# A change to a kernel

A Trainium2 kernel in Tile for eight cores. Each change is traced through the code before it is run; then its result is given, and at the end why.

## The inputs

From the reference program:

~~~python
D_MODEL = 1024
BATCH = 1
SEQ = 2048
DEPTH = 1
PLE_DIM = 256
MIX_WIDTH = D_MODEL
HEAD_DIM = 64
ATT_WIDTH = MIX_WIDTH // 2
N_ATT_HEADS = ATT_WIDTH // HEAD_DIM
SG_WIDTH = MIX_WIDTH - ATT_WIDTH
N_SG_GROUPS = 8
SG_GROUP_DIM = SG_WIDTH // N_SG_GROUPS
CHUNK = 128
Q_BLOCK = 128
D_FF = 4 * D_MODEL
IN_PROJ_WIDTH = 3 * ATT_WIDTH + N_ATT_HEADS + 2 * SG_WIDTH
EPS = 1e-6
kernel_name = "hybrid_fox_gmlp_sandwich_ple"
_drawn_inputs = setup_float32
def setup_float32(seed: int = 0) -> dict:
    key = jax.random.key(0)
    ks = jax.random.split(key, 24)
    n = jax.random.normal
    f32 = jnp.float32
    def gain(k, shape):
        return 1.0 + 0.05 * n(k, shape, f32)
    x = n(ks[0], (BATCH, SEQ, D_MODEL), f32)
    p = n(ks[1], (DEPTH, BATCH, SEQ, PLE_DIM), f32)
    w_in = n(ks[2], (DEPTH, D_MODEL, IN_PROJ_WIDTH), f32) * D_MODEL ** -0.5
    f_bias = (jnp.linspace(1.0, 5.0, N_ATT_HEADS, dtype=f32)[None, :]
              + 0.1 * n(ks[3], (DEPTH, N_ATT_HEADS), f32))
    sg_ln_g = gain(ks[4], (DEPTH, SG_WIDTH))
    sg_ln_b = 0.02 * n(ks[5], (DEPTH, SG_WIDTH), f32)
    sg_w = n(ks[6], (DEPTH, N_SG_GROUPS, CHUNK, CHUNK), f32) * CHUNK ** -0.5
    sg_b = 1.0 + 0.02 * n(ks[7], (DEPTH, N_SG_GROUPS, CHUNK), f32)
    att_out_g = gain(ks[8], (DEPTH, ATT_WIDTH))
    sg_out_g = gain(ks[9], (DEPTH, SG_WIDTH))
    w_out = n(ks[10], (DEPTH, MIX_WIDTH, D_MODEL), f32) * MIX_WIDTH ** -0.5
    pre_mix_g = gain(ks[11], (DEPTH, D_MODEL))
    post_mix_g = gain(ks[12], (DEPTH, D_MODEL))
    pre_ffn_g = gain(ks[13], (DEPTH, D_MODEL))
    post_ffn_g = gain(ks[14], (DEPTH, D_MODEL))
    w_ff1 = n(ks[15], (DEPTH, D_MODEL, D_FF), f32) * D_MODEL ** -0.5
    w_ff2 = n(ks[16], (DEPTH, D_FF, D_MODEL), f32) * D_FF ** -0.5
    ple_w = n(ks[17], (DEPTH, PLE_DIM, D_MODEL), f32) * PLE_DIM ** -0.5
    ple_gate_w = n(ks[18], (DEPTH, D_MODEL, D_MODEL), f32) * D_MODEL ** -0.5
    ple_gate_b = 0.02 * n(ks[19], (DEPTH, D_MODEL), f32)
    return {"x": x, "p": p, "w_in": w_in, "f_bias": f_bias,
            "sg_ln_g": sg_ln_g, "sg_ln_b": sg_ln_b, "sg_w": sg_w, "sg_b": sg_b,
            "att_out_g": att_out_g, "sg_out_g": sg_out_g, "w_out": w_out,
            "pre_mix_g": pre_mix_g, "post_mix_g": post_mix_g,
            "pre_ffn_g": pre_ffn_g, "post_ffn_g": post_ffn_g,
            "w_ff1": w_ff1, "w_ff2": w_ff2,
            "ple_w": ple_w, "ple_gate_w": ple_gate_w, "ple_gate_b": ple_gate_b}
def setup_float32(seed=0):
    import zlib
    import numpy as np
    out = dict(_drawn_inputs(seed))
    spreads = {}
    factors = {'sg_ln_g': 25.573, 'sg_ln_b': 59.997, 'sg_b': 45.445, 'ple_gate_b': 29.08}
    for name, (base, spread) in spreads.items():
        noise = np.random.default_rng([zlib.crc32(name.encode()), seed]).standard_normal(out[name].shape)
        drawn = base * np.exp(spread * noise) if base else spread * noise
        out[name] = __import__('jax').numpy.asarray(drawn.astype(out[name].dtype))
    for name, factor in factors.items():
        out[name] = (out[name] * factor).astype(out[name].dtype)
    return out
def setup_inputs():
    return {k: jnp.asarray(v).astype(jnp.bfloat16) for k, v in setup_float32(0).items()}
~~~

## The kernel

This version passes the check below.

~~~python
import numpy as np
from concourse import bass, mybir
from concourse.libnrt import PhysicalAddress, get_dma_mask_from_physical, logical_to_physical_core_id
BF = mybir.dt.bfloat16
F32 = mybir.dt.float32
AF = mybir.ActivationFunctionType
ALU = mybir.AluOpType
AX = mybir.AxisListType
GROUP = [list(range(8))]
EPS = 1e-6
NORM_MAX = 192.0
DECAY_HI = 56.0
DECAY_LO = 25.0
def input_shard_spec():
    return {}
def kernel(tc, ins, outs):
    nc = tc.nc
    pool_cm = tc.sbuf_pool(name="sb", bufs=1)
    pool = pool_cm.__enter__()
    psum_cm = tc.psum_pool(name="ps", bufs=1)
    psum = psum_cm.__enter__()
    E = mybir.EngineType
    ms = tc.manual_schedule(engines={E.PE, E.Activation, E.SP, E.DVE, E.Pool})
    def T(name, shape, dt, off, bufs=1):
        return pool.tile(shape, dt, name=name, tag=name, offset=off, bufs=bufs)
    O_WOUT, O_FF1, O_GATE, O_PLEW, O_BC = 0, 16384, 81920, 98304, 102400
    O_MISC, O_X, O_PLEV, O_H, O_A, O_B = 110592, 115200, 119296, 123392, 131584, 172672
    wout = T("wout", [128, 8, 1024], BF, O_WOUT)
    wff1 = T("wff1", [128, 8, 4096], BF, O_FF1)
    plew = T("plew", [128, 2, 1024], BF, O_PLEW)
    pmg = T("pmg", [128, 1024], BF, O_BC)
    pfg = T("pfg", [128, 1024], BF, O_BC + 2048)
    gbb = T("gbb", [128, 1024], BF, O_BC + 4096)
    lng = T("lng", [128, 512], BF, O_BC + 6144)
    lnb = T("lnb", [128, 512], BF, O_BC + 7168)
    mo = [O_MISC]
    def M(name, shape, dt):
        n = int(np.prod(shape[1:])) * (2 if dt == BF else 4)
        n = (n + 31) // 32 * 32
        t = T(name, shape, dt, mo[0])
        mo[0] += n
        assert mo[0] <= O_X, mo[0]
        return t
    ident = M("ident", [128, 128], BF)
    tri = M("tri", [128, 128], F32)
    onesf = M("onesf", [128, 128], F32)
    halff = M("halff", [128, 128], F32)
    cols = M("cols", [128, 32], BF)
    fbias = M("fbias", [128, 8], BF)
    e0 = M("e0", [128, 128], BF)
    st = M("st", [128, 64], F32)
    p_t = M("p_t", [128, 2, 256], BF)
    pT = M("pT", [128, 2, 2, 128], BF)
    x = T("x", [128, 2, 1024], BF, O_X)
    plev = T("plev", [128, 2, 1024], BF, O_PLEV)
    aT = T("aT", [128, 8, 256], BF, O_H)
    qk_send = T("qk_send", [128, 8, 256], BF, O_H + 4096)
    w_in = T("w_in", [128, 8, 2568], BF, O_A)
    G = O_GATE
    vf_send_f = T("vf_send", [128, 8, 68], F32, G)
    vf_send = vf_send_f[:].bitcast(BF)
    u_t = T("u_t", [128, 2, 512], BF, G + 2176)
    vg_t = T("vg_t", [128, 2, 512], BF, G + 4224)
    sgw = T("sgw", [128, 8, 128], BF, G + 6272)
    sgwT = T("sgwT", [128, 8, 128], BF, G + 8320)
    ysg = T("ysg", [128, 2, 512], BF, G + 10368)
    ysT = T("ysT", [128, 4, 256], BF, G + 12416)
    gpre, gffn, sgb, gato, gsgo = (cols[:, 0:8], cols[:, 8:16], cols[:, 16:24], cols[:, 24:28], cols[:, 28:32])
    y_send = [T("y_send0", [128, 8, 64], BF, G + 14464), T("y_send1", [128, 8, 64], BF, G)]
    qk_all = T("qk_all", [128, 8, 256], BF, O_B)
    vf_all_f = T("vf_all", [128, 8, 68], F32, O_B + 4096)
    vf_all = vf_all_f[:].bitcast(BF)
    qk2 = T("qk2", [128, 8, 256], BF, O_B + 6272)
    W = T("W", [128, 16, 16], F32, O_B + 10368)
    y_rcv = [T("y_rcv0", [128, 8, 64], BF, O_B + 11392), T("y_rcv1", [128, 8, 64], BF, O_B + 12416)]
    O_V = O_B + 13440
    vps, vo = [], O_V
    for b in range(16):
        if b == 14:
            vo = O_A + 32768
        vps.append(T("vp%d" % b, [128, b + 1, 65], BF, vo))
        vo += ((b + 1) * 130 + 31) // 32 * 32
    NP = 4
    O_P = O_V + 14016
    O_AS = O_P + 2048 * NP
    aTn = T("aTn", [128, 8, 256], BF, O_P)
    ms.__enter__()
    pid = nc.scalar.partition_id()
    loads = []
    def after(d, other):
        tc.add_manual_dep(d.ins, other.ins.name,
                          mybir.DependencyInfo(mybir.DependencyClass.Sync, mybir.DependencyReason.DATA),
                          reason="pace")
    def load(out, in_, lag=2, hold=None):
        d = nc.sync.dma_start(out=out, in_=in_)
        if len(loads) >= lag:
            after(d, loads[-lag])
        if hold is not None:
            after(d, hold)
        loads.append(d)
        return d
    win_src = ins["w_in"][0].rearrange("(k p) c -> p k c", p=128)
    def load_win(c0, c1, k0=0, k1=8, lag=2):
        load(w_in[:, k0:k1, c0:c1], win_src[:, k0:k1, c0:c1], lag=lag)
    for t in range(2):
        nc.scalar.dma_start(out=x[:, t, :], in_=ins["x"][0, bass.ds(pid * 128 + t * 1024, 128), :])
    rows1 = T("rows1", [8, 128], BF, O_V + 6400)
    rows2 = T("rows2", [24, 128], BF, O_V + 6656)
    nc.sync.dma_start(out=rows1[:], in_=ins["pre_mix_g"][0].rearrange("(k p) -> k p", p=128))
    load_win(1024, 1544, 0, 2)
    nc.sync.dma_start(out=fbias[:], in_=ins["f_bias"][0:1, :].broadcast_to([128, 8]))
    nc.sync.dma_start(out=rows2[0:8, :], in_=ins["pre_ffn_g"][0].rearrange("(k p) -> k p", p=128))
    nc.sync.dma_start(out=rows2[8:16, :], in_=ins["sg_b"][0])
    for k in (2, 4, 6):
        load_win(1024, 1544, k, k + 2, lag=9)
    nc.sync.dma_start(out=rows2[16:20, :], in_=ins["att_out_g"][0].rearrange("(k p) -> k p", p=128))
    nc.sync.dma_start(out=rows2[20:24, :], in_=ins["sg_out_g"][0].rearrange("(k p) -> k p", p=128))
    for c0 in (2056, 1544):
        for k2 in range(2):
            load_win(c0, c0 + 512, 4 * k2, 4 * k2 + 4, lag=3)
    load_win(0, 256, lag=3)
    load_win(512, 768, lag=3)
    nc.sync.dma_start(out=sgw[:], in_=ins["sg_w"][0].rearrange("g t s -> t g s"))
    for tl, nm, n in ((lng, "sg_ln_g", 512), (lnb, "sg_ln_b", 512)):
        nc.sync.dma_start(out=tl[:], in_=ins[nm][0:1, :].broadcast_to([128, n]))
    load_win(256, 512, lag=3)
    load_win(768, 1024, lag=3)
    pid_s = nc.sync.partition_id()
    for t in range(2):
        nc.sync.dma_start(out=p_t[:, t, :], in_=ins["p"][0, 0, bass.ds(pid_s * 128 + t * 1024, 128), :])
    load(plew[:], ins["ple_w"][0].rearrange("(k p) c -> p k c", p=128))
    wout_src = ins["w_out"][0].rearrange("(k p) c -> p k c", p=128)
    for c in (2, 3, 0, 1):
        load(wout[:, 2 * c:2 * c + 2, :], wout_src[:, 2 * c:2 * c + 2, :])
    load(pmg[:], ins["post_mix_g"][0:1, :].broadcast_to([128, 1024]))
    ff1_src = ins["w_ff1"][0].rearrange("(k p) c -> p k c", p=128)
    for c in range(2):
        load(wff1[:, :, c * 256:(c + 1) * 256], ff1_src[:, :, c * 256:(c + 1) * 256])
    nc.gpsimd.memset(ident[:], 0.0)
    nc.gpsimd.affine_select(out=ident[:], in_=ident[:], pattern=[[-1, 128]], compare_op=ALU.not_equal, fill=1.0, base=0, channel_multiplier=1)
    mhalf = st[:, 60:61]
    nc.gpsimd.memset(mhalf, -0.5)
    nc.gpsimd.memset(vf_send, 1.0)
    nc.gpsimd.memset(onesf[:], 1.0)
    def rstd(dst, src):
        nc.gpsimd.tensor_scalar(out=dst, in0=src, scalar1=EPS, scalar2=None, op0=ALU.add)
        nc.gpsimd.tensor_tensor(out=dst, in0=dst, in1=mhalf, op=ALU.pow)
    def sumsq(out, in_, n, acc):
        nc.vector.scalar_tensor_tensor(out=out, in0=in_, scalar=1.0 / n, in1=in_, op0=ALU.mult, op1=ALU.mult, accum_out=acc)
    def psg(name):
        return psum.tile([128, 512], F32, name=name, tag="g", bufs=2)
    def psgb(name, k):
        return psum.tile([128, k, 128], BF, name=name, tag="g", bufs=2)
    def psS(name):
        return psum.tile([128, 2, 512], F32, name=name, tag="S", bufs=2)
    junk0 = T("junk0", [128, 1024], BF, O_V + 4096)
    rx = st[:, 2:4]
    zz = T("zz", [128, 512], BF, O_V + 9216)
    blk = M("blk", [128, 2], BF)
    fg = M("fg", [128, 8], F32)
    fgi = M("fgi", [128, 2], mybir.dt.int32)
    nc.vector.memset(zz[:], 0.0)
    wm = psS("wm")
    def warm(n):
        for i in range(n):
            nc.tensor.matmul(wm[:, 0, :], zz[:, 0:128], zz[:], start=True, stop=True)
    warm(8)
    pr = psum.tile([128, 8], BF, name="pr", tag="acc0", bufs=1)
    nc.tensor.transpose(pr[:], rows1[:], ident[0:8, 0:8])
    nc.vector.tensor_copy(cols[:, 0:8], pr[:])
    for t in range(2):
        nc.scalar.activation(junk0[:], x[:, t, :], AF.Square, scale=1.0 / 32.0, accum_out=st[:, t:t + 1])
        rstd(rx[:, t:t + 1], st[:, t:t + 1])
        for k2 in range(2):
            pt = psgb("pt", 4)
            for k in range(4):
                kk = 4 * k2 + k
                nc.tensor.transpose(pt[:, k, :], x[:, t, kk * 128:(kk + 1) * 128], ident[:])
            nc.vector.tensor_tensor(out=aT[:, 4 * k2:4 * k2 + 4, t * 128:(t + 1) * 128], in0=pt[:],
                                    in1=gpre[:, 4 * k2:4 * k2 + 4].unsqueeze(2).broadcast_to([128, 4, 128]), op=ALU.mult)
            warm(2)
    nc.gpsimd.memset(halff[:], 1.0)
    nc.gpsimd.affine_select(out=halff[:], in_=halff[:], pattern=[[0, 128]], compare_op=ALU.is_ge, fill=0.0, base=31, channel_multiplier=-1)
    nc.gpsimd.affine_select(out=tri[:], in_=onesf[:], pattern=[[1, 128]], compare_op=ALU.is_ge, fill=0.0, base=0, channel_multiplier=-1)
    nc.gpsimd.memset(blk[:], 0.0)
    nc.gpsimd.memset(blk[0:64, 0:1], 1.0)
    nc.gpsimd.memset(blk[64:128, 1:2], 1.0)
    nc.gpsimd.memset(e0[:], 0.0)
    nc.gpsimd.memset(e0[0:1, :], 1.0)
    pf = psum.tile([128, 2, 8], F32, name="pf", tag="acc0", bufs=1)
    fl = st[:, 16:32].rearrange("p (t h) -> p t h", t=2)
    fe = st[:, 32:48].rearrange("p (t h) -> p t h", t=2)
    def v_proj(t):
        pv = psg("pv")
        for k in range(8):
            nc.tensor.matmul(pv[:], aT[:, k, t * 128:(t + 1) * 128], w_in[:, k, 1024:1536], start=k == 0, stop=k == 7)
        return pv
    def v_evict(t, pv):
        nc.vector.tensor_scalar(out=vf_send[:, :, t * 66:t * 66 + 64], in0=pv[:].rearrange("p (h d) -> p h d", h=8),
                                scalar1=rx[:, t:t + 1], scalar2=None, op0=ALU.mult)
    rbc = T("rbc", [128, 256], F32, O_V + 7168)
    prb = psum.tile([128, 256], F32, name="prb", tag="acc1", bufs=1)
    dgs = [T("dg%d" % t, [128, 128], F32, O_V + 8192 + 512 * t) for t in range(2)]
    pv0 = v_proj(0)
    for t in range(2):
        for k in range(8):
            nc.tensor.matmul(pf[:, t, :], aT[:, k, t * 128:(t + 1) * 128], w_in[:, k, 1536:1544], start=k == 0, stop=k == 7)
    pv1 = v_proj(1)
    for t in range(2):
        nc.vector.tensor_scalar(out=dgs[t][:], in0=ident[:], scalar1=rx[:, t:t + 1], scalar2=None, op0=ALU.mult)
    v_evict(0, pv0)
    for t in range(2):
        nc.vector.scalar_tensor_tensor(out=fl[:, t, :], in0=pf[:, t, :], scalar=rx[:, t:t + 1], in1=fbias[:], op0=ALU.mult, op1=ALU.add)
    nc.vector.scalar_tensor_tensor(out=fe, in0=fl, scalar=-1.0, in1=fl, op0=ALU.mult, op1=ALU.max)
    nc.scalar.activation(fe, fe, AF.Exp, scale=-1.0)
    nc.scalar.activation(fe, fe, AF.Ln, bias=1.0)
    v_evict(1, pv1)
    for t in range(2):
        nc.tensor.matmul(prb[:, t * 128:(t + 1) * 128], onesf[:], dgs[t][:], start=True, stop=True)
    nc.vector.tensor_copy(rbc[:], prb[:])
    lfs = vf_send_f[:, :, 66:68]
    nc.vector.scalar_tensor_tensor(out=lfs.rearrange("p h t -> p t h"), in0=fl, scalar=0.0, in1=fe, op0=ALU.min, op1=ALU.subtract)
    with tc.collective(replica_groups=GROUP, shared_outs=[vf_all_f[:]], sems=1, stream="vf") as cc:
        (recv,) = cc.sems
        cc.remote_dma_broadcast_einops(vf_all_f[:], vf_send_f[:], remote_sem=recv, rearrange="R p S t -> S p R t")
        cc.wait_inc(recv, 16, acquire=[vf_all_f[:]])
    for k2 in range(4):
        nc.vector.tensor_tensor(out=aTn[:, 2 * k2:2 * k2 + 2, :], in0=aT[:, 2 * k2:2 * k2 + 2, :], in1=rbc[:].unsqueeze(1).broadcast_to([128, 2, 256]), op=ALU.mult)
    def sg_weights():
        pr2 = psum.tile([128, 24], BF, name="pr2", tag="acc1", bufs=1)
        nc.tensor.transpose(pr2[:], rows2[:], ident[0:24, 0:24])
        nc.vector.tensor_copy(cols[:, 8:32], pr2[:])
        pw = psgb("pw", 8)
        for g in range(8):
            nc.tensor.transpose(pw[:, g, :], sgw[:, g, :], ident[:])
        nc.vector.tensor_copy(sgwT[:], pw[:])
        nc.gpsimd.affine_select(out=sgwT[:], in_=sgwT[:], pattern=[[0, 8], [1, 128]], compare_op=ALU.is_ge, fill=0.0, base=0, channel_multiplier=-1)
    def uv(c, dst, t):
        pu = psg("pu")
        for k in range(8):
            nc.tensor.matmul(pu[:], aT[:, k, t * 128:(t + 1) * 128], w_in[:, k, c:c + 512], start=k == 0, stop=k == 7)
        act = nc.scalar.activation(dst[:, t, :], pu[:], AF.Gelu_apprx_tanh, scale=rx[:, t:t + 1])
        return act
    bsts = [T("bst%d" % t, [128, 8], F32, O_V + 6144 + 64 * t) for t in range(2)]
    def ln_a(t):
        nc.vector.bn_stats(out=bsts[t][:, 0:6], in_=vg_t[:, t, :])
        nc.vector.bn_aggr(out=bsts[t][:, 6:8], in_=bsts[t][:, 0:6])
        rstd(bsts[t][:, 7:8], bsts[t][:, 7:8])
    def ln_b(t):
        bst = bsts[t]
        nc.vector.tensor_scalar(out=vg_t[:, t, :], in0=vg_t[:, t, :], scalar1=bst[:, 6:7], scalar2=bst[:, 7:8], op0=ALU.subtract, op1=ALU.mult)
        nc.vector.tensor_tensor(out=vg_t[:, t, :], in0=vg_t[:, t, :], in1=lng[:], op=ALU.mult)
        nc.vector.tensor_tensor(out=vg_t[:, t, :], in0=vg_t[:, t, :], in1=lnb[:], op=ALU.add)
    def sg_mix(t):
        pm = psg("pm")
        for g in range(8):
            nc.tensor.matmul(pm[:, g * 64:(g + 1) * 64], sgwT[:, g, :], vg_t[:, t, g * 64:(g + 1) * 64], start=True, stop=True)
        ys3 = ysg[:, t, :].rearrange("p (g d) -> p g d", g=8)
        nc.vector.tensor_tensor(out=ys3, in0=pm[:].rearrange("p (g d) -> p g d", g=8), in1=sgb.unsqueeze(2).broadcast_to([128, 8, 64]), op=ALU.add)
        nc.vector.tensor_tensor(out=ysg[:, t, :], in0=ysg[:, t, :], in1=u_t[:, t, :], op=ALU.mult)
    def sg_norm(t):
        if t == 0:
            sumsq(u_t[:, t, :], ysg[:, t, :], 512, st[:, 4 + t:5 + t])
        else:
            nc.scalar.activation(u_t[:, t, :], ysg[:, t, :], AF.Square, scale=float(512 ** -0.5), accum_out=st[:, 4 + t:5 + t])
        rstd(st[:, 6 + t:7 + t], st[:, 4 + t:5 + t])
    def sg_scale(t):
        nc.vector.tensor_scalar(out=ysg[:, t, :], in0=ysg[:, t, :], scalar1=st[:, 6 + t:7 + t], scalar2=None, op0=ALU.mult)
    pys = {}
    def sg_transpose_mm(t):
        pys[t] = psgb("py", 4)
        for k in range(4):
            nc.tensor.transpose(pys[t][:, k, :], ysg[:, t, k * 128:(k + 1) * 128], ident[:])
    def sg_transpose_ev(t):
        nc.vector.tensor_tensor(out=ysT[:, :, t * 128:(t + 1) * 128], in0=pys[t][:], in1=gsgo.unsqueeze(2).broadcast_to([128, 4, 128]), op=ALU.mult)
    def ple_t(t):
        pp = psgb("pp", 2)
        for k in range(2):
            nc.tensor.transpose(pp[:, k, :], p_t[:, t, k * 128:(k + 1) * 128], ident[:])
        nc.vector.tensor_copy(pT[:, t, :, :], pp[:])
    def ple_m(t, big):
        for n in range(2):
            for k in range(2):
                nc.tensor.matmul(big[n], pT[:, t, k, :], plew[:, k, n * 512:(n + 1) * 512], start=k == 0, stop=k == 1)
            nc.scalar.copy(plev[:, t, n * 512:(n + 1) * 512], big[n])
    def qk_proj():
        for mt in range(4):
            for w in range(2):
                pq = psg("pq")
                for k in range(8):
                    nc.tensor.matmul(pq[:, 0:256], w_in[:, k, w * 512 + mt * 128:w * 512 + mt * 128 + 128], aTn[:, k, :], start=k == 0, stop=k == 7)
                for hh in range(2):
                    hs = slice(hh * 64, hh * 64 + 64)
                    eng = nc.vector.tensor_copy if w == 0 and mt != 2 else nc.scalar.copy
                    eng(qk_send[w * 64:w * 64 + 64, mt * 2 + hh, :], pq[hs, 0:256])
            yield mt
    cw = T("cw", [128, 5, 16], F32, O_AS + 1088)
    def cumulative():
        nc.vector.tensor_copy(cw[:, 0, :].rearrange("p (t r) -> p r t", t=2), vf_all_f[:, :, 66:68])
        pc = psum.tile([128, 3, 16], F32, name="pc", tag="acc0", bufs=1)
        for i, m in enumerate((tri, onesf, halff)):
            nc.tensor.matmul(pc[:, i, :], m[:], cw[:, 0, :], start=True, stop=True)
        nc.vector.tensor_copy(cw[:, 2:5, :], pc[:])
        nc.vector.tensor_tensor_scan(out=cw[:, 1, :], data0=cw[:, 3, :], data1=cw[:, 3, :], initial=0.0, op0=ALU.add, op1=ALU.bypass)
        nc.vector.tensor_tensor(out=cw[:, 1, :], in0=cw[:, 1, :], in1=cw[:, 3, :], op=ALU.subtract)
        nc.vector.tensor_tensor(out=cw[:, 2, :], in0=cw[:, 2, :], in1=cw[:, 1, :], op=ALU.add)
        nc.vector.tensor_tensor(out=cw[:, 4, :], in0=cw[:, 4, :], in1=cw[:, 1, :], op=ALU.add)
        nc.vector.tensor_tensor(out=W[:], in0=cw[:, 4, :].unsqueeze(2).broadcast_to([128, 16, 16]), in1=cw[:, 2, :].unsqueeze(1).broadcast_to([128, 16, 16]), op=ALU.subtract)
        nc.vector.tensor_scalar(out=W[:], in0=W[:], scalar1=DECAY_HI, scalar2=None, op0=ALU.min)
        dd, ok = cw[:, 0, :], cw[:, 1, :]
        nc.vector.tensor_tensor(out=dd, in0=cw[:, 2, :], in1=cw[:, 4, :], op=ALU.subtract)
        nc.vector.tensor_scalar(out=ok, in0=dd, scalar1=-DECAY_HI, scalar2=None, op0=ALU.is_ge)
        nc.vector.scalar_tensor_tensor(out=ok, in0=dd, scalar=DECAY_LO, in1=ok, op0=ALU.is_le, op1=ALU.mult)
        nc.vector.tensor_reduce(out=fg[:, 4:6], in_=ok.rearrange("p (t r) -> p t r", t=2), axis=AX.X, op=ALU.min)
    sq = T("sq", [128, 2, 8, 128], BF, O_P)
    sc = fg[:, 0:2]
    def flag_a(t):
        ts = slice(t * 128, (t + 1) * 128)
        if t == 0:
            nc.vector.tensor_tensor(out=sq[:, t, :, :], in0=qk_all[:, :, ts], in1=qk_all[:, :, ts], op=ALU.mult)
        else:
            nc.scalar.activation(sq[:, t, :, :], qk_all[:, :, ts], AF.Square)
    def flag_n(t):
        pn = psum.tile([128, 16], F32, name="pn", tag="acc0", bufs=1) if t == 0 else psg("pn")
        for r in range(8):
            nc.tensor.matmul(pn[:, 2 * r:2 * r + 2], sq[:, t, r, :], blk[:], start=True, stop=True)
        return pn
    def flag_b(t, pn):
        nc.vector.tensor_reduce(out=fg[:, 2:3], in_=pn[:, 0:16], axis=AX.X, op=ALU.max)
        nc.vector.scalar_tensor_tensor(out=fg[:, 3:4], in0=fg[:, 2:3], scalar=NORM_MAX, in1=fg[:, 4 + t:5 + t], op0=ALU.is_le, op1=ALU.mult)
        pk = psum.tile([128, 1], F32, name="pk", tag="acc1", bufs=1) if t == 0 else psg("pk")
        nc.tensor.matmul(pk[:, 0:1], onesf[:], fg[:, 3:4], start=True, stop=True)
        return pk
    def flag_c(t, pk):
        if t == 0:
            nc.vector.tensor_scalar(out=sc[:, 0:1], in0=pk[:, 0:1], scalar1=127.5, scalar2=0.125, op0=ALU.is_ge, op1=ALU.mult)
        else:
            nc.vector.scalar_tensor_tensor(out=sc[:, 1:2], in0=pk[:, 0:1], scalar=127.5, in1=sc[:, 0:1], op0=ALU.is_ge, op1=ALU.mult)
            nc.vector.tensor_scalar(out=fgi[:], in0=sc, scalar1=8.0, scalar2=None, op0=ALU.mult)
    def make_vp(b):
        eng = nc.gpsimd if b >= 5 and b % 2 else nc.vector
        for t in range(2):
            n = min(8, b + 1 - 8 * t)
            if n > 0:
                eng.tensor_tensor(out=vps[b][:, 8 * t:8 * t + n, :], in0=vf_all[:, 0:n, t * 66:t * 66 + 65],
                                  in1=W[:, b, 8 * t:8 * t + n].unsqueeze(2).broadcast_to([128, n, 65]), op=ALU.mult)
    uv(2056, vg_t, 0)
    uv(2056, vg_t, 1)
    ln_a(0)
    uv(1544, u_t, 0)
    sg_weights()
    ln_a(1)
    for mt in qk_proj():
        if mt == 0:
            ln_b(0)
            ln_b(1)
        if mt == 1:
            cumulative()
    with tc.collective(replica_groups=GROUP, shared_outs=[qk_all[:]], sems=1, stream="qk") as cc:
        (recv,) = cc.sems
        cc.remote_dma_broadcast_einops(qk_all[:], qk_send[:], remote_sem=recv, rearrange="R p S t -> S p R t")
        cc.wait_inc(recv, 16, acquire=[qk_all[:]])
    sg_mix(0)
    sg_norm(0)
    hold_qk = uv(1544, u_t, 1)
    nc.scalar.activation(W[:], W[:], AF.Exp)
    ple_t(0)
    ple_t(1)
    sg_mix(1)
    sg_norm(1)
    ple_m(0, [psS("pl")[:, 0, :] for n in range(2)])
    make_vp(0)
    qk_ev = qk_all[:].rearrange("p (r two) t -> p r two t", two=2)
    qk2_ev = qk2[:].rearrange("p (r two) t -> p r two t", two=2)
    qk3 = T("qk3", [128, 4, 128], BF, G + 4224)
    def raw_copies():
        nc.vector.tensor_copy(qk3[64:128, :, :], qk_all[0:64, 0:4, 0:128])
        nc.vector.tensor_copy(qk3[0:64, 0:2, :], qk_ev[64:128, 0:2, 0, 0:128])
    def qk_copies(t):
        ts = slice(t * 128, (t + 1) * 128)
        kw = dict(scalar2=8.0, op0=ALU.mult, op1=ALU.mult)
        hi, lo = sc[64:128, t:t + 1], sc[0:64, t:t + 1]
        nc.vector.tensor_scalar(out=qk2[64:128, :, ts], in0=qk_all[0:64, :, ts], scalar1=lo, **kw)
        nc.vector.tensor_scalar(out=qk2_ev[0:64, :, 0, ts], in0=qk_ev[64:128, :, 0, ts], scalar1=hi, **kw)
        if t == 1:
            nc.vector.tensor_scalar(out=qk2_ev[0:64, :, 1, 0:128], in0=qk_ev[64:128, :, 0, 0:128], scalar1=hi, **kw)
    def warm2(n):
        w2 = psg("w2")
        for i in range(n):
            nc.tensor.matmul(w2[:], ident[:], wout[:, 4 + i % 4, 0:512], start=True, stop=True)
    for c in range(2, 16):
        load(wff1[:, :, c * 256:(c + 1) * 256], ff1_src[:, :, c * 256:(c + 1) * 256], hold=hold_qk if c == 2 else None)
    for tl, nm, n in ((pfg, "post_ffn_g", 1024), (gbb, "ple_gate_b", 1024)):
        load(tl[:], ins[nm][0:1, :].broadcast_to([128, n]))
    groups = {}
    def scores(g, pr_):
        th = g // 2
        kb0 = 2 * pr_
        t, r = kb0 // 8, kb0 % 8
        q0 = 4 * g if kb0 < 4 * g + 2 else 4 * g + 2
        nq = 4 * g + 4 - q0
        rq = q0 % 8
        S = psS("S")
        tsl = slice(t * 128, (t + 1) * 128)
        qsl = slice(th * 128, (th + 1) * 128)
        if g == 0:
            k_even, q_up = qk3[0:64, pr_, :], qk3[64:128, 4 - nq:4, :]
        else:
            k_even, q_up = qk2[0:64, r + (1 if th == 1 and t == 0 else 0), tsl], qk2[64:128, rq:rq + nq, qsl]
        nc.tensor.matmul(S[:, 0, 0:nq * 128], k_even, qk_all[0:64, rq:rq + nq, qsl], start=True, stop=True)
        nc.tensor.matmul(S[:, 1, 0:nq * 128], qk_all[64:128, r + 1, tsl], q_up, start=True, stop=True)
        return g, pr_, S, kb0, q0, nq
    def probs(g, pr_, S, kb0, q0, nq):
        P = T("P", [128, 2, 512], BF, O_P, bufs=NP)
        nc.scalar.activation(P[:, :, 0:nq * 128], S[:, :, 0:nq * 128], AF.Exp, scale=sc[:, 0:1] if g == 0 else 0.125)
        for i in range(2):
            kb = kb0 + i
            if kb >= q0:
                o = (kb - q0) * 128
                nc.gpsimd.affine_select(out=P[:, i, o:o + 128], in_=P[:, i, o:o + 128], pattern=[[1, 128]], compare_op=ALU.is_ge, fill=0.0, base=0, channel_multiplier=-1)
        return g, pr_, P, kb0, q0
    def av(g, pr_, P, kb0, q0):
        if pr_ == 0:
            groups[g] = [psum.tile([128, 512], F32, name="acc%d" % i, tag="acc%d" % i, bufs=1) for i in range(2)]
        acc = groups[g]
        for i in range(2):
            kb = kb0 + i
            for b in range(max(q0, kb), 4 * g + 4):
                o = (b - q0) * 128
                for hf in range(2):
                    ps_ = slice(64 * hf, 64 * hf + 64)
                    nc.tensor.matmul(acc[hf][:, (b - 4 * g) * 65:(b - 4 * g) * 65 + 65], P[ps_, i, o:o + 128], vps[b][ps_, kb, :],
                                     start=(kb == 0 and b == 4 * g), stop=(kb == 4 * g + 3), skip_group_check=True)
        if g < 2 and pr_ != 2 * g + 1:
            nc.tensor.matmul(acc[0][:, 260:512], ident[:], plev[:, 0, 0:252], start=False, stop=True, skip_group_check=True)
        if pr_ == 2 * g + 1:
            asum = T("asum%d" % g, [128, 4, 65], F32, O_AS)
            nc.vector.tensor_copy(asum[:], acc[0][:, 0:260].rearrange("p (b d) -> p b d", b=4))
            nc.vector.tensor_tensor(out=asum[:], in0=asum[:], in1=acc[1][:, 0:260].rearrange("p (b d) -> p b d", b=4), op=ALU.add)
            rec = T("rec%d" % g, [128, 4], F32, O_AS + 1056)
            nc.vector.tensor_scalar(out=rec[:], in0=asum[:, :, 64], scalar1=1e-37, scalar2=None, op0=ALU.max)
            nc.vector.reciprocal(rec[:], rec[:])
            ys = y_send[g // 2]
            nc.vector.tensor_tensor(out=ys[:, (4 * g) % 8:(4 * g) % 8 + 4, :], in0=asum[:, :, 0:64], in1=rec[:].unsqueeze(2).broadcast_to([128, 4, 64]), op=ALU.mult)
    h = T("h", [128, 2, 1024], BF, O_H)
    cT = [T("cT0", [128, 8, 128], BF, O_H + 4096), T("cT1", [128, 8, 128], BF, O_H + 6144)]
    rh2 = st[:, 8:10]
    flags = {}
    def read_flags():
        for th in range(2):
            flags[th] = nc.values_load(fgi[0:1, th:th + 1], min_val=0, max_val=1, skip_runtime_bounds_check_because="a 0/1 flag")
    def exact(th, o_diag, o_tmp):
        nk = 8 * th + 8
        with tc.If(flags[th] < 1):
            sfx = str(th)
            offs = [o_tmp]
            def tmp(name, shape, dt):
                t_ = T(name + sfx, shape, dt, offs[0])
                offs[0] += int(np.prod(shape[1:])) * (2 if dt == BF else 4)
                return t_
            cd = T("cd" + sfx, [128, nk, 128], F32, o_diag)
            strip = tmp("strip", [128, 15, 128], BF)
            mk = tmp("mk", [128, 8, 128], BF)
            px = tmp("px", [128, 512], BF)
            pxT = tmp("pxT", [128, 4, 128], BF)
            qb = tmp("qb", [128, 128], BF)
            ax = tmp("ax", [128, 64], F32)
            mx = tmp("mx", [128, 16], F32)
            nc.vector.tensor_scalar(out=mx[:], in0=cw[:, 2, :], scalar1=-8.0, scalar2=None, op0=ALU.mult)
            nc.vector.tensor_tensor(out=cd[:], in0=ident[:].unsqueeze(1).broadcast_to([128, nk, 128]),
                                    in1=mx[:, 0:nk].unsqueeze(2).broadcast_to([128, nk, 128]), op=ALU.mult)
            nc.vector.memset(strip[:, 0:7, :], 0.0)
            nc.vector.memset(strip[:, 7:15, :], -1.0e30)
            nc.gpsimd.affine_select(out=strip[:, 7, :], in_=strip[:, 7, :], pattern=[[1, 128]], compare_op=ALU.is_gt, fill=0.0, base=0, channel_multiplier=-1)
            with tc.For_i(0, 8) as i:
                nc.vector.tensor_copy(qb[64:128, :], qk_all[0:64, bass.ds(i, 1), th * 128:(th + 1) * 128].rearrange("p a b -> p (a b)"))
                nc.vector.tensor_copy(mk[:], strip[:, bass.ds(7 - i, 8), :])
                def scores(c):
                    ps = psg("sx")
                    kb = 4 * c
                    nc.tensor.matmul(ps[:], qb[64:128, :], qk_all[64:128, kb % 8:kb % 8 + 4, (kb // 8) * 128:(kb // 8 + 1) * 128], start=True, stop=False)
                    if kb >= 8 * th:
                        nc.tensor.matmul(ps[:], ident[:], mk[:, kb - 8 * th:kb - 8 * th + 4, :], start=False, stop=False)
                    nc.tensor.matmul(ps[:], onesf[:], cd[:, kb:kb + 4, :], start=False, stop=True)
                    return ps
                for c in range(nk // 4):
                    nc.vector.tensor_reduce(out=mx[:, c:c + 1], in_=scores(c)[:], axis=AX.X, op=ALU.max)
                nc.vector.tensor_reduce(out=mx[:, 4:5], in_=mx[:, 0:nk // 4], axis=AX.X, op=ALU.max)
                nc.vector.tensor_scalar(out=mx[:, 4:5], in0=mx[:, 4:5], scalar1=-0.125, scalar2=None, op0=ALU.mult)
                for c in range(nk // 4):
                    ps = scores(c)
                    nc.scalar.activation(px[:], ps[:], AF.Exp, scale=0.125, bias=mx[:, 4:5], accum_out=mx[:, 8 + c:9 + c])
                    pt = psgb("ptx", 4)
                    for j in range(4):
                        nc.tensor.transpose(pt[:, j, :], px[:, j * 128:(j + 1) * 128], ident[:])
                    nc.vector.tensor_copy(pxT[:], pt[:])
                    pa = psg("pax")
                    for j in range(4):
                        kb = 4 * c + j
                        nc.tensor.matmul(pa[:, 0:64], pxT[:, j, :], vf_all[:, kb % 8, (kb // 8) * 66:(kb // 8) * 66 + 64], start=j == 0, stop=j == 3)
                    if c == 0:
                        nc.vector.tensor_copy(ax[:], pa[:, 0:64])
                    else:
                        nc.vector.tensor_tensor(out=ax[:], in0=ax[:], in1=pa[:, 0:64], op=ALU.add)
                nc.vector.tensor_reduce(out=mx[:, 5:6], in_=mx[:, 8:8 + nk // 4], axis=AX.X, op=ALU.add)
                nc.vector.reciprocal(mx[:, 5:6], mx[:, 5:6])
                nc.vector.tensor_scalar(out=y_send[th][:, bass.ds(i, 1), :].rearrange("p a b -> p (a b)"), in0=ax[:], scalar1=mx[:, 5:6], scalar2=None, op0=ALU.mult)
    def y_exchange(t):
        with tc.collective(replica_groups=GROUP, shared_outs=[y_rcv[t][:]], sems=1, stream="y%d" % t) as cc:
            (recv,) = cc.sems
            cc.remote_dma_broadcast_einops(y_rcv[t][:], y_send[t][:], remote_sem=recv, rearrange="R p S d -> S p R d")
            cc.wait_inc(recv, 16, acquire=[y_rcv[t][:]])
    class OutProj:
        def __init__(self, t, alloc_po, alloc_t):
            self.t, self.alloc_po, self.alloc_t = t, alloc_po, alloc_t
            sfx = str(t)
            self.tt = T("tt" + sfx, [128, 1024], BF, G + 2176)
            self.jk = T("jk" + sfx, [128, 1024], BF, G + 6272 - 2048 * t)
            self.yn = T("yn" + sfx, [128, 512], BF, G + 10368)
            self.yT = T("yT" + sfx, [128, 4, 128], BF, G + 11392)
            self.s = T("sp" + sfx, [128, 8], F32, O_AS + 1408 + 32 * t)
            self.po = {}
        def pre(self, n, k0=0, k1=4):
            t = self.t
            if k0 == 0:
                self.po[n] = self.alloc_po(n)
            for k in range(k0, k1):
                nc.tensor.matmul(self.po[n], ysT[:, k, t * 128:(t + 1) * 128], wout[:, 4 + k, n * 512:(n + 1) * 512], start=k == 0, stop=False)
        def norm_y(self):
            s = self.s
            yr = y_rcv[self.t][:].rearrange("p r d -> p (r d)")
            sumsq(self.jk[:, 0:512], yr, 512, s[:, 0:1])
            rstd(s[:, 1:2], s[:, 0:1])
        def scale_y(self):
            s = self.s
            yr = y_rcv[self.t][:].rearrange("p r d -> p (r d)")
            nc.vector.tensor_scalar(out=self.yn[:], in0=yr, scalar1=s[:, 1:2], scalar2=None, op0=ALU.mult)
        def trans_y(self):
            py = self.alloc_t(0)
            for k in range(4):
                nc.tensor.transpose(py[:, k, :], self.yn[:, k * 128:(k + 1) * 128], ident[:])
            nc.vector.tensor_tensor(out=self.yT[:], in0=py[:], in1=gato.unsqueeze(2).broadcast_to([128, 4, 128]), op=ALU.mult)
        def post(self, n, k0=0, k1=4):
            for k in range(k0, k1):
                nc.tensor.matmul(self.po[n], self.yT[:, k, :], wout[:, k, n * 512:(n + 1) * 512], start=False, stop=k == 3)
            if k1 < 4:
                return
            nc.scalar.activation(self.jk[:, n * 512:(n + 1) * 512], self.po[n], AF.Square, scale=1.0 / 32.0, accum_out=self.s[:, 2 + n:3 + n])
        def resid(self):
            s, t = self.s, self.t
            nc.vector.tensor_tensor(out=s[:, 4:5], in0=s[:, 2:3], in1=s[:, 3:4], op=ALU.add)
            rstd(s[:, 4:5], s[:, 4:5])
            for n in range(2):
                sl = slice(n * 512, (n + 1) * 512)
                nc.vector.scalar_tensor_tensor(out=self.tt[:, sl], in0=self.po[n], scalar=s[:, 4:5], in1=pmg[:, sl], op0=ALU.mult, op1=ALU.mult)
                nc.vector.tensor_tensor(out=h[:, t, sl], in0=self.tt[:, sl], in1=x[:, t, sl], op=ALU.add)
        def trans_h(self, n):
            pt = self.alloc_t(n)
            for k in range(4):
                nc.tensor.transpose(pt[:, k, :], h[:, self.t, n * 512 + k * 128:n * 512 + (k + 1) * 128], ident[:])
            nc.vector.tensor_tensor(out=cT[self.t][:, 4 * n:4 * n + 4, :], in0=pt[:], in1=gffn[:, 4 * n:4 * n + 4].unsqueeze(2).broadcast_to([128, 4, 128]), op=ALU.mult)
        def scale_h(self):
            s, r = self.s, rh2[:, self.t:self.t + 1]
            nc.scalar.activation(self.jk[:], h[:, self.t, :], AF.Square, scale=1.0 / 32.0, accum_out=s[:, 5:6])
            nc.vector.tensor_scalar(out=r, in0=s[:, 5:6], scalar1=EPS, scalar2=None, op0=ALU.add)
            nc.vector.tensor_tensor(out=rm2[:, self.t:self.t + 1], in0=r, in1=r, op=ALU.mult)
            nc.vector.reciprocal(r, r)
            nc.vector.tensor_scalar(out=rsc[:, self.t:self.t + 1], in0=r, scalar1=1.0 / 32.0, scalar2=None, op0=ALU.mult)
    rsc = st[:, 10:12]
    rm2 = st[:, 12:14]
    def acc_t(name, i):
        return psum.tile([128, 4, 128], BF, name=name, tag="acc%d" % i, bufs=1)
    wff2a = T("wff2a", [128, 16, 1024], BF, O_A)
    ff2_src = ins["w_ff2"][0].rearrange("(k p) c -> p k c", p=128)
    for c in range(8):
        load(wff2a[:, 2 * c:2 * c + 2, :], ff2_src[:, 2 * c:2 * c + 2, :])
    pairs = [(g, i) for g in range(4) for i in range(2 * g + 2)]
    prev = None
    op0 = OutProj(0, lambda n: psg("po")[:], lambda n: psgb("pt", 4))
    VF = lambda b: (lambda: make_vp(b))
    fl1 = []
    after_s = {
        0: [VF(4)],
        1: [VF(9), VF(6), lambda: fl1.append(flag_n(1))],
        2: [lambda: fl1.append(flag_b(1, fl1[0])), lambda: sg_transpose_ev(0), VF(8), lambda: flag_c(1, fl1[1])],
        3: [lambda: qk_copies(1), lambda: sg_transpose_mm(1)],
        4: [VF(11), lambda: sg_transpose_ev(1), VF(10)],
        6: [read_flags],
        7: [VF(13)],
        8: [lambda: exact(0, O_H, G + 2176), lambda: y_exchange(0), lambda: op0.pre(0), VF(12), VF(15)],
        9: [VF(14)],
        10: [op0.norm_y],
        11: [op0.scale_y],
        12: [op0.trans_y],
        13: [lambda: op0.post(0)],
        14: [lambda: op0.pre(1)],
        15: [lambda: op0.post(1)],
        16: [op0.resid],
    }
    avs = {2: [0], 3: [1], 5: [2, 3], 6: [4], 7: [5], 9: [6, 7], 10: [8], 11: [9], 12: [10], 13: [11], 15: [12, 13],
           16: [14], 17: [15], 18: [16], 19: [17], 20: [18], 21: [19]}
    flag_a(0)
    flag_a(1)
    warm2(5)
    pn0 = flag_n(0)
    raw_copies()
    sg_scale(0)
    first = [scores(*pairs[n]) for n in range(2)]
    pk0 = flag_b(0, pn0)
    make_vp(1)
    sg_transpose_mm(0)
    flag_c(0, pk0)
    qk_copies(0)
    sg_scale(1)
    make_vp(5)
    make_vp(7)
    make_vp(2)
    make_vp(3)
    done = []
    for n in range(22):
        if n < 20:
            done.append(probs(*(first[n] if n < 2 else scores(*pairs[n]))))
        for f in after_s.get(n, ()):
            f()
        for m in avs.get(n, ()):
            av(*done[m])
    op0.trans_h(0)
    op0.trans_h(1)
    exact(1, O_P, O_V)
    y_exchange(1)
    op1 = OutProj(1, lambda n: psS("po1")[:, 0, :], lambda n: acc_t("pt1", n))
    op1.pre(0)
    op1.pre(1)
    hT = [T("hT0", [128, 32, 128], BF, O_A + 32768), T("hT1", [128, 32, 128], BF, O_WOUT)]
    def ff1(t):
        for f4 in range(8):
            pf1 = psg("pf1")
            for f in range(4):
                for k in range(8):
                    c = (f4 * 4 + f) * 128
                    nc.tensor.matmul(pf1[:, f * 128:(f + 1) * 128], wff1[:, k, c:c + 128], cT[t][:, k, :], start=k == 0, stop=k == 7)
            rl = T("rl%d" % t, [128, 512], BF, O_B + 33024 + 2048 * t, bufs=2)
            nc.scalar.activation(rl[:], pf1[:], AF.Relu)
            nc.vector.tensor_tensor(out=hT[t][:, f4 * 4:f4 * 4 + 4, :].rearrange("p a b -> p (a b)"), in0=rl[:], in1=rl[:], op=ALU.mult)
            yield f4
    for i in ff1(0):
        if i == 2:
            op1.norm_y()
            op1.scale_y()
            op0.scale_h()
        if i == 3:
            op1.trans_y()
        if i == 4:
            op1.post(0)
            op1.post(1)
            op1.resid()
        if i == 6:
            op1.trans_h(0)
            op1.trans_h(1)
            op1.scale_h()
    for _ in ff1(1):
        pass
    wff2b = T("wff2b", [128, 16, 1024], BF, O_B)
    for c in range(8):
        load(wff2b[:, 2 * c:2 * c + 2, :], ff2_src[:, 16 + 2 * c:18 + 2 * c, :])
    gate = T("gate", [128, 8, 1024], BF, O_GATE)
    gate_src = ins["ple_gate_w"][0].rearrange("(k p) c -> p k c", p=128)
    for c in range(4):
        load(gate[:, 2 * c:2 * c + 2, :], gate_src[:, 2 * c:2 * c + 2, :])
    F = O_FF1
    rcv = T("rcv", [128, 2, 8, 1024], BF, F)
    gT = [T("gT0", [128, 8, 128], BF, F + 32768), T("gT1", [128, 8, 128], BF, F + 34816)]
    ob = [T("ob0", [128, 1024], BF, F + 36864), T("ob1", [128, 1024], BF, F + 38912)]
    hbt = [T("hb%d" % t, [128, 1024], BF, F + 41216 + 6144 + 8192 * t) for t in range(2)]
    sfs = [T("sf%d" % t, [128, 8], F32, F + 40960 + 32 * t) for t in range(2)]
    jks = [T("jf%d" % t, [128, 1024], BF, F + 41216 + 8192 * t) for t in range(2)]
    tfs = [T("tf%d" % t, [128, 1024], BF, F + 41216 + 2048 + 8192 * t) for t in range(2)]
    def ff2_mm(t, n, pf2):
        for k in range(32):
            w = wff2a[:, k, n * 512:(n + 1) * 512] if k < 16 else wff2b[:, k - 16, n * 512:(n + 1) * 512]
            nc.tensor.matmul(pf2, hT[t][:, k, :], w, start=k == 0, stop=k == 31)
        s = sfs[t]
        nc.scalar.activation(jks[t][:, n * 512:(n + 1) * 512], pf2, AF.Square, scale=rsc[:, t:t + 1], accum_out=s[:, n:n + 1])
        if n == 0:
            nc.gpsimd.tensor_scalar(out=s[:, 0:1], in0=s[:, 0:1], scalar1=EPS, scalar2=None, op0=ALU.add)
    def ff2_post(t, pf2):
        s, tt, hb = sfs[t], tfs[t], hbt[t]
        nc.gpsimd.tensor_scalar(out=s[:, 2:3], in0=s[:, 1:2], scalar1=s[:, 0:1], scalar2=rm2[:, t:t + 1], op0=ALU.add, op1=ALU.mult)
        nc.gpsimd.tensor_tensor(out=s[:, 2:3], in0=s[:, 2:3], in1=mhalf, op=ALU.pow)
        for n in range(2):
            sl = slice(n * 512, (n + 1) * 512)
            nc.vector.scalar_tensor_tensor(out=tt[:, sl], in0=pf2[n], scalar=s[:, 2:3], in1=pfg[:, sl], op0=ALU.mult, op1=ALU.mult)
            nc.vector.tensor_tensor(out=hb[:, sl], in0=tt[:, sl], in1=h[:, t, sl], op=ALU.add)
    def gate_tr(t, before=None):
        for n in range(2):
            if before:
                before(n)
            pt = acc_t("ptg", n)
            for k in range(4):
                nc.tensor.transpose(pt[:, k, :], hbt[t][:, (4 * n + k) * 128:(4 * n + k + 1) * 128], ident[:])
            nc.scalar.copy(gT[t][:, 4 * n:4 * n + 4, :], pt[:])
    def gate_bias(pg, c0, c1):
        nc.tensor.matmul(pg, e0[:], gbb[:, c0:c1], start=True, stop=False)
    def gate_mm(t, pg, c0, c1):
        for k in range(8):
            nc.tensor.matmul(pg, gT[t][:, k, :], gate[:, k, c0:c1], start=False, stop=k == 7)
    def gate_out(t, pg, c0, c1):
        sg = T("sg%d" % c0, [128, 512], BF, F + 57728 + (c0 // 256) * 1024)[:, 0:c1 - c0]
        nc.scalar.activation(sg, pg, AF.Sigmoid)
        nc.vector.tensor_tensor(out=sg, in0=sg, in1=plev[:, t, c0:c1], op=ALU.mult)
        nc.vector.tensor_tensor(out=ob[t][:, c0:c1], in0=sg, in1=hbt[t][:, c0:c1], op=ALU.add)
    def gather(cc, pieces):
        for arm in tc.SwitchCoreId([E.Pool, E.SP], n=256):
            me = arm.logical % 8
            phys = [logical_to_physical_core_id((arm.logical - me + r) % 128, arm.node_id_4, trn_type="TRN2") for r in range(8)]
            dst = phys[0]
            if me == 0:
                total = sum(bin(get_dma_mask_from_physical(phys[r], dst)).count("1") for r in range(1, 8))
                cc.wait_entry_barrier(synchronizes=[rcv[:, t, :, c0:c1] for _, t, c0, c1 in pieces])
            else:
                pa = PhysicalAddress.from_phys(dst, node_id=arm.node_id_4)
            for sem, t, c0, c1 in pieces:
                src = ob[t][:, c0:c1]
                land = rcv[:, t, :, c0:c1]
                if me == 0:
                    orow = outs[0][0, t * 1024:(t + 1) * 1024, c0:c1].rearrange("(r p) c -> p r c", r=8)
                    nc.sync.dma_start(out=orow[:, 0, :], in_=src)
                    cc.wait_inc(sem, total, acquire=[land])
                    nc.sync.dma_start(out=orow[:, 1:8, :], in_=land[:, 1:8, :])
                else:
                    cc.remote_dma(land[:, me, :], src, remote_sem=sem, pid=pa.pnc, routing_id=pa.rid,
                                  dma_engine_mask=get_dma_mask_from_physical(phys[me], dst))
    with tc.collective(replica_groups=GROUP, shared_outs=[rcv[:]], sems=6, stream="out") as cc:
        pf2_0 = [psum.tile([128, 512], F32, name="pf2", tag="acc%d" % n, bufs=1)[:] for n in range(2)]
        pf2_1 = [psS("pf2")[:, 0, :] for n in range(2)]
        ff2_mm(0, 0, pf2_0[0])
        ff2_mm(0, 1, pf2_0[1])
        ff2_post(0, pf2_0)
        ff2_mm(1, 0, pf2_1[0])
        gate_tr(0)
        for c0, c1 in ((0, 512), (512, 768)):
            pg = psg("pg")[:, 0:c1 - c0]
            gate_bias(pg, c0, c1)
            gate_mm(0, pg, c0, c1)
            gate_out(0, pg, c0, c1)
        gather(cc, [(cc.sems[0], 0, 0, 768)])
        ff2_mm(1, 1, pf2_1[1])
        ff2_post(1, pf2_1)
        pg = psg("pg")[:, 0:256]
        gate_bias(pg, 768, 1024)
        gate_mm(0, pg, 768, 1024)
        ple_m(1, [psum.tile([128, 512], F32, name="pl", tag="acc%d" % n, bufs=1)[:] for n in range(2)])
        gate_out(0, pg, 768, 1024)
        gather(cc, [(cc.sems[1], 0, 768, 1024)])
        pg1 = [(psg("pg") if q < 2 else psS("pg")[:, 0, :])[:, 0:256] for q in range(4)]
        def before(q):
            for i in range(6 - q):
                nc.tensor.matmul(pg1[q], ident[:], gbb[:, 0:256], start=True, stop=True)
            gate_bias(pg1[q], q * 256, q * 256 + 256)
        gate_tr(1, before)
        for q in range(4):
            if q >= 2:
                gate_bias(pg1[q], q * 256, q * 256 + 256)
            gate_mm(1, pg1[q], q * 256, q * 256 + 256)
            gate_out(1, pg1[q], q * 256, q * 256 + 256)
        gather(cc, [(cc.sems[2 + q], 1, q * 256, q * 256 + 256) for q in range(4)])
    ms.__exit__(None, None, None)
    psum_cm.__exit__(None, None, None)
    pool_cm.__exit__(None, None, None)
~~~

## The check

Each version is built for the chip and then run in the instruction-level simulator with its race detector on. The run must end, and the outputs must be finite and agree with the reference within bounds. A version can fail by a data race, a semaphore race, a deadlock, NaN or inf, wrong values, a read of memory that it has not written, or a refusal by the build. The simulator fills memory that was never written with NaN and refuses most reads of bytes that still belong to an earlier tile. Tile gives a tile its slot at its first write; tiles of one tag take their slots in the order in which the code first writes them, while other ready work may be reordered; a deadlock over slots is found when the kernel is built.

## Change 1, to the kernel above

~~~diff
--- before.py
+++ after.py
@@ -580,22 +580,23 @@
     VF = lambda b: (lambda: make_vp(b))
     fl1 = []
     after_s = {
-        0: [VF(4)],
-        1: [VF(9), VF(6), lambda: fl1.append(flag_n(1))],
-        2: [lambda: fl1.append(flag_b(1, fl1[0])), lambda: sg_transpose_ev(0), VF(8), lambda: flag_c(1, fl1[1])],
-        3: [lambda: qk_copies(1), lambda: sg_transpose_mm(1)],
-        4: [VF(11), lambda: sg_transpose_ev(1), VF(10)],
+        0: [lambda: fl1.append(flag_b(1, fl1[0])), VF(4)],
+        1: [VF(9), VF(6), lambda: flag_c(1, fl1[1])],
+        2: [VF(8)],
+        3: [lambda: qk_copies(1)],
+        4: [VF(11), VF(10)],
         6: [read_flags],
         7: [VF(13)],
-        8: [lambda: exact(0, O_H, G + 2176), lambda: y_exchange(0), lambda: op0.pre(0), VF(12), VF(15)],
-        9: [VF(14)],
-        10: [op0.norm_y],
-        11: [op0.scale_y],
-        12: [op0.trans_y],
-        13: [lambda: op0.post(0)],
-        14: [lambda: op0.pre(1)],
-        15: [lambda: op0.post(1)],
-        16: [op0.resid],
+        8: [lambda: exact(0, O_H, G + 2176), lambda: y_exchange(0), VF(12), VF(15)],
+        9: [lambda: sg_scale(1), lambda: sg_transpose_mm(0), lambda: sg_transpose_ev(0)],
+        10: [lambda: sg_transpose_mm(1), lambda: sg_transpose_ev(1)],
+        11: [lambda: op0.pre(0), op0.norm_y],
+        12: [op0.scale_y, VF(14)],
+        13: [op0.trans_y],
+        14: [lambda: op0.post(0)],
+        15: [lambda: op0.pre(1)],
+        16: [lambda: op0.post(1)],
+        17: [op0.resid],
     }
     avs = {2: [0], 3: [1], 5: [2, 3], 6: [4], 7: [5], 9: [6, 7], 10: [8], 11: [9], 12: [10], 13: [11], 15: [12, 13],
            16: [14], 17: [15], 18: [16], 19: [17], 20: [18], 21: [19]}
@@ -608,10 +609,9 @@
     first = [scores(*pairs[n]) for n in range(2)]
     pk0 = flag_b(0, pn0)
     make_vp(1)
-    sg_transpose_mm(0)
+    fl1.append(flag_n(1))
     flag_c(0, pk0)
     qk_copies(0)
-    sg_scale(1)
     make_vp(5)
     make_vp(7)
     make_vp(2)
@@ -644,8 +644,9 @@
             nc.vector.tensor_tensor(out=hT[t][:, f4 * 4:f4 * 4 + 4, :].rearrange("p a b -> p (a b)"), in0=rl[:], in1=rl[:], op=ALU.mult)
             yield f4
     for i in ff1(0):
+        if i == 1:
+            op1.norm_y()
         if i == 2:
-            op1.norm_y()
             op1.scale_y()
             op0.scale_h()
         if i == 3:
~~~

### Trace

**1. The diff, hunk by hunk.**
- `after_s` 0 to 4: `flag_b(1)` moves to n=0 and `flag_c(1)` to n=1. The `sg_transpose_*` calls leave n=2, 3 and 4. Touches `fg`, `sc`, `fgi` and PSUM tag `g`.
- `after_s` 8: `op0.pre(0)` leaves; `exact(0, O_H, G + 2176)` and `y_exchange(0)` stay.
- `after_s` 9 and 10: `sg_scale(1)` and both transposes with their evictions arrive. Touches `ysg`, `st`, `ysT`, tag `g`.
- `after_s` 11 to 17: the op0 chain moves one step later or so, and `VF(14)` goes from 9 to 12. Touches `yn0`, `yT0`, `jk0`, `tt0`, `vp14`, tag `g`.
- Before the loop: `fl1.append(flag_n(1))` replaces `sg_transpose_mm(0)`, and `sg_scale(1)` goes away.
- `ff1(0)`: `op1.norm_y()` moves from i=2 to i=1. Touches `jk1`, `sp1`, `y_rcv1`.

**2. The flag chain.** `flag_n(1)` reads `sq[:, 1]`, which `flag_a(1)` writes beforehand with an ACT Square. Its `pn` comes from `psg`, after `w2`. `flag_b(1, fl1[0])` at n=0 finds `fl1[0]` already appended, and the `pk` it returns becomes `fl1[1]`, which `flag_c(1, fl1[1])` uses at n=1. The list indices are right.

Does `flag_b(1)` overwrite `fg[:, 2:4]` too soon? `flag_b(0)` reads `fg[:, 3:4]` through a PE matmul into `pk0`. The later DVE write is a WAR that Tile tracks. `flag_c(0)` writes `sc[:, 0:1]` before `flag_c(1)` reads it on the same tracked tile. `qk_copies(1)` at n=3 still follows `flag_c(1)`. This closes.

**3. `sq` against the `P` slots.** `sq` occupies O_P to O_P+4096, which is P slots 0 and 1. `probs(0)` needs `sq` released, and its last reader `flag_n(1)` now stands earlier on PE, before the loop. The move loosens this constraint.

**4. PSUM tag `g`, two slots.** First writes run in this order: `w2`, `pn`, `pk`, then at n=8 the `sx`/`ptx`/`pax` tiles in the If, `py`(0) at n=9, `py`(1) at n=10, `po`(0) at n=11, `pt` at n=13, `po`(1) at n=15. From n=11 `po`(0) holds one slot until `resid` at n=17. `pt` takes the other at n=13 and is evicted in the same call, then `po`(1) takes it. `trans_h` comes after n=17. There are never three live tiles, so the tag by itself causes no stall.

**5. `VF(14)` at n=12.** The pairs are indices 0-1 for g=0, 2-5 for g=1, 6-11 for g=2 and 12-19 for g=3. `vps[14]` is first read by g=3, that is `av(12)`, and `avs[15]` holds `[12, 13]`. The write at n=12 precedes that. `W` at O_B+10368 is not replaced before then. This closes.

**6. The delayed `ysg` transposes: what else uses those bytes?** `ysg` is `T("ysg", [128, 2, 512], BF, G + 10368)`, 2048 bytes per partition, so G+10368 to G+12416. Both t halves belong to one tile.

`exact(0, O_H, G + 2176)` lays its temporaries down from G+2176:
- `strip0`: 15·128·2 = 3840, ends at G+6016.
- `mk0`: 2048, ends at G+8064.
- `px0`: 1024, ends at G+9088.
- `pxT0`: 1024, ends at G+10112.
- `qb0`: 256, ends at G+10368.
- `ax0`: 64·4 = 256, G+10368 to G+10624.
- `mx0`: 16·4 = 64, G+10624 to G+10688.

So `ax0` and `mx0` lie inside the first 320 bytes of `ysg[:, 0, :]`. Is `ysg` finished by then?

**7. Order before the change.** `sg_scale(0)`, `sg_transpose_mm(0)` and `sg_scale(1)` ran before the loop, and `sg_transpose_mm(1)` at n=3. The last `ysg` reader was therefore n=3, well ahead of `exact` at n=8. `ysg` could be released and `mx0` take its place.

**8. Order after the change.** At n=8, `exact(0)` traces as its first DVE instruction `nc.vector.tensor_scalar(out=mx[:], in0=cw[:, 2, :], ...)`, the first write of `mx0`. That write needs the bytes of `ysg`, so `ysg` must be released, and a tile's release depends on all its accessors.

The accessors now include, at n=9, `sg_scale(1)`:
`nc.vector.tensor_scalar(out=ysg[:, t, :], in0=ysg[:, t, :], ...)`
and the PE transposes `nc.tensor.transpose(pys[t][:, k, :], ysg[:, t, ...], ident[:])` at n=9 and n=10.

**9. Can another order rescue it?** The kernel runs under `tc.manual_schedule(engines={PE, Activation, SP, DVE, Pool})`, so each of these engines keeps the written order. On DVE, `mx0`'s write stands before `sg_scale(1)`. The write of `mx0` waits for the release of `ysg`; the release waits for `sg_scale(1)`; `sg_scale(1)` stands behind the write of `mx0` on the same queue. That is a closed cycle on one engine.

PE adds a second: the If body's matmuls wait on `cd0`, which is made from `mx0`, while the `ysg` transposes stand behind that body.

Could the If not being taken avoid it? Slots are given when the kernel is built, and the If is scheduled as one unit either way, so the runtime value of `flags[0]` does not matter.

**10. Would it instead be a stale read?** That would need `mx0` to be placed while `ysg` still has accessors to come. Slot assignment at first write, against a release that follows all accessors, stops the kernel before any such read. The stall is met first, during the build.

**11. Other overlays in region G.** `qk3` (G+4224 to G+5248) is read only by the g=0 scores, before n=8. `u_t`, `vg_t`, `sgw` and `sgwT` have their last reads in `sg_mix`/`sg_norm`/`sg_weights`, also before n=8. `yn0` (G+10368) and `yT0` (G+11392) are written at n=12 and n=13, after the transposes at n=9 and n=10. `ysT` is at G+12416, outside `exact`'s range, and is evicted at n=10 before `op0.pre(0)` at n=11. Only `ax0` and `mx0` clash.

**12. `op1.norm_y` at i=1.** It reads `y_rcv1`, acquired by `y_exchange(1)` earlier, and writes `jk1` at G+4224, whose earlier users are done. `scale_y` at i=2 still follows. This closes.

**13. Weighing.** The flag moves, the `g` rotation, `vp14` and `norm_y` hold. The certain fault is the 320-byte overlap: `exact(0)` claims bytes of `ysg` at n=8 while `sg_scale(1)` and the transposes of `ysg` now come at n=9 and n=10 on in-order engines. It does not depend on data or timing. The forecast is a deadlock over a slot, found when the kernel is built.

Verdict before the run: it deadlocks (chance of passing: 4 in 100).

### Result

The version deadlocked.

~~~text
concourse.bass_interp.DeadlockException: Deadlock detected!
Tile mx0_820 (needed by I-812, BassTileConditionalBlock from kernel.py::454) is waiting for a slot of tag 'mx0' (without tag= or offset=, a tile's tag is its name) of pool 'sb' (bufs=1); live tiles on the bytes of that tag's free slots: ysg_130.
If tiles on the same bytes must be live at the same time, give one of them other bytes, for example with offset= or a larger ring window.
Core 0, ins I-890, InstRemoteDMABroadcastHostgenTriggerAnt from kernel.py::509 deadlocked waiting for instruction I-812, BassTileConditionalBlock from kernel.py::454 to start in instruction I-890
Core 0, ins I-891, InstRegisterAlu from kernel.py::509 deadlocked waiting for instruction I-890, InstRemoteDMABroadcastHostgenTriggerAnt from kernel.py::509 to start in instruction I-891
Core 0, ins I-892, InstRemoteDMABroadcastHostgenTriggerAnt from kernel.py::511 deadlocked waiting for instruction I-888, InstTensorScalarPtr from kernel.py::507 to complete in instruction I-892
Core 0, ins I-892, InstRemoteDMABroadcastHostgenTriggerAnt from kernel.py::511 deadlocked waiting for instruction I-890, InstRemoteDMABroadcastHostgenTriggerAnt from kernel.py::509 to complete in instruction I-892
Core 0, ins I-892, InstRemoteDMABroadcastHostgenTriggerAnt from kernel.py::511 deadlocked waiting for instruction I-891, InstRegisterAlu from kernel.py::509 to start in instruction I-892
Core 0, ins I-893, InstRemoteWaitInc from kernel.py::512 deadlocked waiting for instruction I-892, InstRemoteDMABroadcastHostgenTriggerAnt from kernel.py::511 to complete in instruction I-893
Core 0, ins I-893, InstRemoteWaitInc from kernel.py::512 deadlocked waiting for instruction I-890, InstRemoteDMABroadcastHostgenTriggerAnt from kernel.py::509 to start in instruction I-893
Core 0, ins I-894, InstTensorTensor from kernel.py::345 deadlocked waiting for instruction I-812, BassTileConditionalBlock from kernel.py::454 to start in instruction I-894
[cut]
~~~

## Trying a fix

Steps 6 to 9 found this fault. The message's `mx0_820`, needed by the conditional block I-812, waits on the bytes of the live tile `ysg_130`. A repair must give `exact(0)` bytes clear of `ysg`; moving its base keeps the transposes at n=9 and n=10.

~~~diff
--- before.py
+++ after.py
@@ -588,5 +588,5 @@
         6: [read_flags],
         7: [VF(13)],
-        8: [lambda: exact(0, O_H, G + 2176), lambda: y_exchange(0), VF(12), VF(15)],
+        8: [lambda: exact(0, O_H, G + 1024), lambda: y_exchange(0), VF(12), VF(15)],
         9: [lambda: sg_scale(1), lambda: sg_transpose_mm(0), lambda: sg_transpose_ev(0)],
         10: [lambda: sg_transpose_mm(1), lambda: sg_transpose_ev(1)],
~~~

The temporaries take 8512 bytes, so they end at G+9536, 832 bytes before `ysg`. They start where `y_send1` ends. The new overlap is the tail of `vf_send`, whose broadcast was issued long before n=8 and must finish anyway before `y_send1` is written. The other bytes belong to finished tiles. The remaining risk is a fault in the moved flag or projection chain that the deadlock hid; their PSUM rotation seems sound. Chance of passing: 88 in 100.

The patched version passed the check.

The run confirms that starting the temporaries of `exact(0)` at `G + 1024` cures the fault. It did not run on a chip, and no run tested the moved flag steps, `VF(14)` or `op1.norm_y()` alone. No line of the change is taken back. The block now shares the tail of `vf_send`, from G+1024 to G+2176, so it also has to follow the read of that tile by its broadcast. Bytes clear of `ysg` are not the only repair: accessors of `ysg` put back ahead of the block, as in the passing kernel, would also break the cycle.

## Why change 1 failed

The deciding rule is that a tile gives up its bytes only after all its accessors, while the engines listed in `tc.manual_schedule` keep written order. A later tile placed on those bytes therefore cannot be first written while an accessor is still to come that must itself wait behind that write.

The same offset stood in the passing kernel. There the last reader of `ysg`, `sg_transpose_mm(1)`, was in entry 3, ahead of the block in entry 8.

On a chip. The build stops while the instructions are being ordered, so no program exists and nothing reaches a chip.

The trace in hindsight. The forecast was right, for the real cause. Steps 6 to 9 decided it and hold: the byte sum, the moved accessors and the cycle through in-order engines. The stop during the build also settles step 10. Step 3's "`probs(0)` needs `sq` released" rests on a guess about slot choice: the `P` ring has 4 slots of 2048 bytes and `sq` covers only the first two. The moves that steps 2, 4, 5 and 12 closed cause no failure in the patched version, which keeps them.

To carry over. When a change moves a tile's last readers later past a conditional block, or past any other code that first writes tiles placed by offset, add up the offsets of every tile first written there and check that none shares bytes with the tile while accessors still to come stand behind that code on in-order engines.
